# A change to a kernel

A Trainium2 kernel in raw Bass. Each change is traced through the code before it is run; then its result is given, and at the end why.

## The inputs

From the reference program:

~~~python
D_MODEL = 1024
BATCH = 1
SEQ = 512
DEPTH = 1
DEC_BATCH = 8
DEC_SEQ = 4
PAST_LEN = 2048
PAGE_SIZE = 128
CONV_W = D_MODEL // 2
CONV_K = 3
HEAD_DIM = 64
N_HEADS = (D_MODEL // 2) // HEAD_DIM
N_KV = 2
GROUP = N_HEADS // N_KV
ATT_W = N_HEADS * HEAD_DIM
KV_W = N_KV * HEAD_DIM
WINDOW = 128
Q_BLOCK = WINDOW
ATT_SCALE = HEAD_DIM ** -0.5
N_BRANCH = 2
IN_W = 3 * CONV_W + ATT_W + 2 * KV_W + N_BRANCH * D_MODEL
N_EXPERTS = 32
TOP_K = 4
D_FF = D_MODEL
SWIGLU_ALPHA = 1.702
SWIGLU_LIMIT = 7.0
MOE_BLOCK = 128
PLE_DIM = 256
RMS_EPS = 1e-5
kernel_name = "hybrid_gated_conv_swa_moe_step"
_drawn_inputs = setup_inputs
def setup_inputs(seed: int = 0) -> dict:
    key = jax.random.key(seed)
    ks = jax.random.split(key, 32)
    f32 = jnp.float32
    wb = min(WINDOW, PAST_LEN)
    nrm = lambda k, shape, s: jax.random.normal(k, shape, f32) * s
    gain = lambda k, shape: 1.0 + 0.01 * jax.random.normal(k, shape, f32)
    return {
        "x_prompt": nrm(ks[0], (BATCH, SEQ, D_MODEL), 1.0),
        "x_sample": nrm(ks[1], (DEC_BATCH, DEC_SEQ, D_MODEL), 1.0),
        "state_conv": nrm(ks[2], (DEPTH, DEC_BATCH, CONV_K - 1, CONV_W), 0.5),
        "cache_k": nrm(ks[3], (DEPTH, DEC_BATCH, wb, N_KV, HEAD_DIM), 1.0),
        "cache_v": nrm(ks[4], (DEPTH, DEC_BATCH, wb, N_KV, HEAD_DIM), 1.0),
        "p_prompt": nrm(ks[5], (DEPTH, BATCH, SEQ, PLE_DIM), 1.0),
        "p_sample": nrm(ks[6], (DEPTH, DEC_BATCH, DEC_SEQ, PLE_DIM), 1.0),
        "g_mix": gain(ks[7], (DEPTH, D_MODEL)),
        "w_in": nrm(ks[8], (DEPTH, D_MODEL, IN_W), D_MODEL ** -0.5),
        "conv_w": nrm(ks[9], (DEPTH, CONV_K, CONV_W), CONV_K ** -0.5),
        "sinks": nrm(ks[10], (DEPTH, N_HEADS), 0.5),
        "w_branch": nrm(ks[11], (DEPTH, N_BRANCH, CONV_W, D_MODEL), CONV_W ** -0.5),
        "w_out": nrm(ks[12], (DEPTH, D_MODEL, D_MODEL), D_MODEL ** -0.5),
        "g_ffn": gain(ks[13], (DEPTH, D_MODEL)),
        "w_router": nrm(ks[14], (DEPTH, D_MODEL, N_EXPERTS), D_MODEL ** -0.5),
        "b_router": nrm(ks[15], (DEPTH, N_EXPERTS), 0.01),
        "w_up": nrm(ks[16], (DEPTH, N_EXPERTS, D_MODEL, 2 * D_FF), D_MODEL ** -0.5),
        "b_up": nrm(ks[17], (DEPTH, N_EXPERTS, 2 * D_FF), 0.01),
        "w_down": nrm(ks[18], (DEPTH, N_EXPERTS, D_FF, D_MODEL), D_FF ** -0.5),
        "b_down": nrm(ks[19], (DEPTH, N_EXPERTS, D_MODEL), 0.01),
        "g_ple": gain(ks[20], (DEPTH, D_MODEL)),
        "w_ple_gate": nrm(ks[21], (DEPTH, D_MODEL, D_MODEL), D_MODEL ** -0.5),
        "w_ple": nrm(ks[22], (DEPTH, PLE_DIM, D_MODEL), PLE_DIM ** -0.5),
        "g_final": gain(ks[23], (D_MODEL,)),
    }
def setup_inputs(seed=0):
    import zlib
    import numpy as np
    out = dict(_drawn_inputs(seed))
    spreads = {}
    factors = {'b_up': 8.0, 'b_down': 8.0, 'g_ple': 200.0, 'g_final': 196.224}
    for name, (base, spread) in spreads.items():
        noise = np.random.default_rng([zlib.crc32(name.encode()), seed]).standard_normal(out[name].shape)
        drawn = base * np.exp(spread * noise) if base else spread * noise
        out[name] = __import__('jax').numpy.asarray(drawn.astype(out[name].dtype))
    for name, factor in factors.items():
        out[name] = (out[name] * factor).astype(out[name].dtype)
    return out
~~~

## The kernel

This version passes the check below. Parts that the changes do not touch are left out, as marked.

~~~python
import math
from contextlib import ExitStack
import numpy as np
import concourse.bass as bass
from concourse import mybir
F32 = mybir.dt.float32
F32R = mybir.dt.float32r
I32 = mybir.dt.int32
U32 = mybir.dt.uint32
ALU = mybir.AluOpType
ACT = mybir.ActivationFunctionType
AX_X = mybir.AxisListType.X
P = 128
# ... lines 14 to 18 left out
T = SEQ + TS
# ... lines 20 to 33 left out
NEXP, TOPK = 32, 4
# ... lines 35 to 37 left out
ALPHA, LIMIT = 1.702, 7.0
SILU_MAX = ALPHA * LIMIT / (1.0 + math.exp(-ALPHA * LIMIT))
SLOPE = [2.0 ** (-8.0 * (h + 1) / NH) for h in range(NH)]
CH = 2048
PP_ORDER = [0, 4, 1, 2, 3]
PP_BANK = [2, 1, 4, 1, 4]
BIAS_SLOT = [3, 0, 3, 3, 3]
GATE_SLOT = [1, 0, 1, 0, 1]
RAW_MIX = 4
SPL_MIX = 2
SETS = 3
CAP = 32 * SETS
LAPS = (T - 1) // CAP
LB = 256
Z_CHUNKS = 9
PAIRS = 4
BR_CHUNKS = 3 * PAIRS
WO_CHUNKS = 4
KH = KT // 2
WO_OF = [[0, 2], [1, 3]]
ORDER = [4, 0, 1, 2, 3]
AT = [ORDER.index(i) for i in range(NT)]
# ... lines 60 to 70 stand in the diff
KROWS = 1024
PLE_CHUNKS = 4
def tiles_after(c):
    return 2 * (c + 1)
TB = tiles_after(Z_CHUNKS + BR_CHUNKS - 1) + NT
ROUT = 8
FILL0 = 8
FILL = 8
FILL1 = 5
X_SLOT = [0, 1, 2, 2, 3]
R0S = 5
def build(nc, A, O):
    with ExitStack() as ctx:
        def sem(name):
            return ctx.enter_context(nc.semaphore(name))
        SB0 = (nc.sbuf_base + 31) // 32 * 32
        nc.alloc_sbuf_tensor("slab", [P, 212800 // 4], F32)
        def at(name, shape, dt, off):
            n = int(np.prod(shape[1:])) * 4
            assert off + n <= 212800, (name, off + n)
            return nc.alloc_sbuf_tensor_at(name, shape, dt, offset=SB0 + off)
        CB = CH * 4
        raw2 = [at(f"raw_pair{q}", [P, 2 * CH], F32, 2 * q * CB) for q in range(BLK // 2)]
        raw = [raw2[s // 2][:, CH * (s % 2):CH * (s % 2) + CH] for s in range(BLK)]
        wh = [at(f"wh{s}", [P, CH], F32R, (4 + s if s < 2 else 10) * CB) for s in range(3)]
        wl = [at(f"wl{s}", [P, CH], F32R, (6 + s if s < 2 else 11) * CB) for s in range(3)]
        XA, XB = 8 * CB, 10 * CB
        R0 = 12 * CB
        R1 = R0 + 2 * KT * T * 4
        R2 = R1 + 2 * KT * T * 4
# ... lines 101 to 103 left out
        yTh = at("yTh", [P, 2 * CT, T], F32R, R1)
        yTl = at("yTl", [P, 2 * CT, T], F32R, R1 + KT * T * 4)
        xin = at("xin", [P, NT, D], F32, R1)
        brow = at("brow", [NEXP, 3 * D], F32, R1 + NT * D * 4)
# ... lines 108 to 116 left out
        strow = at("strow", [16, CW], F32, R1 + 32768)
# ... lines 118 to 126 left out
        qTl = at("qTl", [P, CT, SEQ], F32R, R1 + KT * T * 4)
        kTh = at("kTh", [P, SEQ], F32R, R1)
        kTl = at("kTl", [P, SEQ], F32R, R1 + T * 4)
# ... lines 130 to 139 left out
        wo_h = [wh[1], wh[2], wh[0], at("wo_h3", [P, CH], F32R, 8 * CB)]
        wo_l = [wl[1], wl[2], wl[0], at("wo_l3", [P, CH], F32R, 9 * CB)]
        hrow = at("hrow", [P, NT, D], F32, R0)
        mrow = at("mrow", [P, 2, D], F32, R1)
        gffn = at("gffn", [P, D], F32, R1 + 20480)
        wr = at("wr", [P, KT, NEXP], F32, R1 + 24576)
        brt = at("brt", [P, NEXP], F32, R1 + 25600)
        hTf = at("hTf", [P, 2, KT * P], F32, R1 + 26112)
        gfc = at("gfc", [P, KT], F32, R1 + 34304)
        lgp = at("lgp", [P, 2, P], F32, R1 + 18432)
# ... lines 150 to 162 left out
        key = at("key", [P, NT * TOPK], F32, off); off += (NT * TOPK * 4 + 31) // 32 * 32
        slot = at("slot", [P, NT * TOPK], F32, off); off += (NT * TOPK * 4 + 31) // 32 * 32
        mask = at("mask", [P, NT, NEXP], F32, off); off += (NT * NEXP * 4 + 31) // 32 * 32
        before = at("before", [P, NT, NEXP], F32, off); off += (NT * NEXP * 4 + 31) // 32 * 32
        all4 = at("all4", [P, 4, NEXP], F32, R2 + 12672)
        over = at("over", [P, 2], F32, off); off += (32 + 31) // 32 * 32
        pos = at("pos", [P, 2], F32, off); off += (32 + 31) // 32 * 32
        oh16 = at("oh16", [P, 2, MAXOVER], F32, R0 + 34304)
        ohk = at("ohk", [P, 2, MAXOVER], F32, R0 + 34048)
        kov = at("kov", [P, 2], F32, R0 + 34240)
        keyc = at("keyc", [P, 1], F32, off); off += 32
        place = at("place_of", [P, 1], F32, off); off += 32
        past = at("past", [P, 1], F32, off); off += 32
        smal = at("smal", [P, 1], F32, off); off += 32
        cnt2 = at("cnt2", [P, 1], F32, off); off += 32
        flag = at("flag", [P, NT * TOPK], F32, off); off += (NT * TOPK * 4 + 31) // 32 * 32
        flag0 = at("flag0", [P, NT * TOPK], F32, off); off += (NT * TOPK * 4 + 31) // 32 * 32
        tabE = at("tabE", [1, 64], I32, off); off += (256 + 31) // 32 * 32
        tabN = at("tabN", [1, 8], I32, off); off += (32 + 31) // 32 * 32
        assert off <= R0 + 26624
        ahead2 = at("ahead_pair", [P, 2 * CH], F32, R1 + 8192)
        ahead = [ahead2[:, 0:CH], ahead2[:, CH:], at("ahead_last", [P, CH], F32, R0 + 26624)]
# ... lines 185 to 190 stand in the diff
        acT2 = at("acT2", [P, 2 * SETS, P], F32, R0 + 8192)
        yrow = at("yrow", [P, D], F32, R0 + 12288)
        Bsel = at("Bsel", [P, NT * TOPK, NB], F32, R2)
        iota = at("iota", [P, P], F32, R2 + 4352)
        rank1 = at("rank1", [P, NT * TOPK, P], F32, R0)
        entry = at("entry", [P, NT * TOPK, 2, NB], F32, R0 + 10240)
        blk = at("blk", [P, NB], F32, R2 + 12416)
        padi = at("padi", [P, NB], F32, R2 + 4864)
        which = at("which", [P, NB], F32, R2 + 7168)
        plain = at("plain", [P, NB], F32, R2 + 7424)
        dstf = at("dstf", [P, NB], F32, R2 + 7680)
        turn = at("turn", [P, P], F32, R2 + 13312)
        bup = at("bup", [8, 512], F32R, R2 + 5120)
        bsel = at("bsel", [8, SETS, P], F32R, R2 + 35328)
        bself = at("bself", [8, SETS * P], F32, R1 + 16384)
        hot0 = at("hot0", [P, NT, P], F32, R2 + 7168)
        ent0 = at("ent0", [P, NT], F32, R2 + 9728)
        pad0 = at("pad0", [P, 1], F32, R2 + 9760)
        hot1 = at("hot1", [P, NT, P], F32, R2 + 9792)
        ent1 = at("ent1", [P, NT], F32, R2 + 12352)
        pad1 = at("pad1", [P, 1], F32, R2 + 12384)
        bd3 = at("bd3", [3 * NEXP, D], F32R, R2 + 13824)
# ... lines 213 to 217 left out
        pl_h = at("pl_h", [P, CH], F32R, R1 + 8192)
        pl_l = at("pl_l", [P, CH], F32R, 3 * CB)
# ... lines 220 to 223 left out
        hq = [at(f"hq{i}", [P, WF[i]], F32, R1 + (0, 4096, 24576, 28672, 32768)[i]) for i in range(NT)]
# ... lines 225 to 241 left out
        gate_r = [at("gate_r0", [P, CH], F32, R1 + 16384), raw[4], raw[5], raw[8]]
        gate_l = [at(f"gate_l{g}", [P, CH], F32R, o) for g, o in enumerate((R1 + 16384, 4 * CB, 5 * CB, 8 * CB))]
        gate_h = [at(f"gate_h{g}", [P, CH], F32R, o) for g, o in enumerate((R1 + 8192, 6 * CB, 7 * CB, 9 * CB))]
# ... lines 245 to 286 left out
        bsel2f = at("bsel2f", [8, SBANKS, P], F32, R1 + 6144)
        bsel2 = at("bsel2", [8, SBANKS, P], F32R, R1 + 7168)
# ... lines 289 to 302 left out
        landed = [sem(f"landed{s}") for s in range(BLK)]
# ... lines 304 to 372 left out
        order_step = sem("order_step")
        tab_done = sem("tab_done")
        rows_out = [sem("rows_out_even"), sem("rows_out_odd")]
        pool_set = sem("pool_set")
        ent_done = sem("ent_done")
        rank_hot = sem("rank_hot")
        row0_step = sem("row0_step")
        row1_step = sem("row1_step")
        row_mm = sem("row_mm")
        hot_done = sem("hot_done")
        row_step = sem("row_step")
        io_in = sem("io_in")
        bup_in = sem("bup_in")
        bd_in = sem("bd_in")
        b_one = sem("b_one")
        gsum_done = sem("gsum_done")
        gs_hi = sem("gs_hi")
        gs_lo = sem("gs_lo")
        gs_tr = sem("gs_tr")
        gs_ev = sem("gs_ev")
        bd_mm = sem("bd_mm")
        h_add = sem("h_add")
        h_out = sem("h_out")
        gathered = sem("gathered")
        ahead_in = sem("ahead_in")
        xh_done = sem("xh_done")
        lin_done = sem("lin_done")
        silu_done = sem("silu_done")
        act_rows = sem("act_rows")
        ah_done = sem("ah_done")
        y_done = sem("y_done")
        y_side = sem("y_side")
        yn_done = sem("yn_done")
        scattered = sem("scattered")
        zeroed = sem("zeroed")
        y_in = sem("y_in")
        pair_sum = sem("pair_sum")
        y_add = sem("y_add")
        p_in = sem("p_in")
        ple_in = sem("ple_in")
        pl_hi = sem("pl_hi")
        pl_lo = sem("pl_lo")
        pick_in = sem("pick_in")
        picked = sem("picked")
        yh_done = sem("yh_done")
        yl_done = sem("yl_done")
        gf_in = sem("gf_in")
        gf4_in = sem("gf4_in")
        nlo_half = sem("nlo_half")
        nhi_half = sem("nhi_half")
# ... lines 423 to 444 left out
        used = [7, 6, 6, 6] + [0] * 8
        lead = [1, 1, 1] + [0] * 9
        def small_block(i):
            return isinstance(i, int) and i in SMALL
# ... lines 449 to 453 left out
        def _(sp):
            for i in range(NT):
# ... lines 456 to 460 left out
                if i == 2:
                    sp.dma_start(raw[0][:], A["w_mix"][0]).then_inc(landed[0], 16)
            for c in range(1, RAW_MIX):
                sp.dma_start(raw[c][:], A["w_mix"][c]).then_inc(landed[c], 16)
# ... lines 465 to 480 left out
            for c in range(RAW_MIX, NM):
                sp.wait_ge(split_done, c - RAW_MIX + 1)
                sp.dma_start(raw[c % RAW_MIX][:], A["w_mix"][c]).then_inc(landed[c % RAW_MIX], 16)
# ... lines 484 to 514 left out
            w_up, w_dn = A["w_up_pairs"], A["w_down_pairs"]
            def one(w, e, l):
                part = w[e, l // 2, :, CH * (l % 2):CH * (l % 2) + CH]
                return part if isinstance(e, int) else part.rearrange("e p n -> (e p) n")
            sp.wait_ge(split_done, 22)
            sp.dma_start(raw[1][:], one(w_up, 0, 1)).then_inc(landed[1], 16)
# ... lines 521 to 524 left out
            sp.dma_start(raw[3][:], A["w_ple_chunks"][0]).then_inc(ple_in, 16)
            sp.wait_ge(split_done, NM)
            sp.dma_start(raw[0][:], one(w_up, 0, 0)).then_inc(landed[0], 16)
            for n, i in enumerate(ORDER):
                if n == 0:
                    sp.wait_ge(tr_done, NT + 1)
                    sp.dma_start(raw[2][:], one(w_up, 0, 2)).then_inc(landed[2], 16)
                    sp.wait_ge(tiles_done, TB - NT + 1)
                    for m in (5, 7):
                        sp.dma_start(raw[m][:], one(w_up, 0, m)).then_inc(landed[m], 16)
                    for m in (10, 11):
                        sp.dma_start(raw[m][:], one(w_dn, 0, m - UPC)).then_inc(landed[m], 16)
                if n == NT - 1:
                    sp.wait_ge(tiles_done, TB)
                    sp.dma_start(iota[:], A["c_iota"]).then_inc(io_in, 16)
                    sp.dma_start(turn[:], A["c_turn"]).then_inc(io_in, 16)
                    sp.dma_start(bself[:], A["c_bsel"]).then_inc(io_in, 16)
                    for m in (4, 6):
                        sp.dma_start(raw[m][:], one(w_up, 0, m)).then_inc(landed[m], 16)
                rows = slice(P * i, P * i + ROWS[i])
                sp.wait_ge(wo_ev, n + 1)
                if i < NT - 1:
                    sp.dma_start(h_dram[rows], hrow[:, i, :]).then_inc(h_out, 16)
                else:
                    for j in range(4):
                        sp.dma_start(h_dram[rows, QD * j:QD * j + QD], hrow[TS * j:TS * j + TS, i, 0:QD]).then_inc(h_out, 16)
                sp.wait_ge(m_done, n + 1)
                if i < NT - 1:
                    sp.dma_start(m_dram[rows], mrow[:, n % 2, :]).then_inc(rows_out[n % 2], 16)
                else:
                    for j in range(4):
                        sp.dma_start(m_dram[rows, QD * j:QD * j + QD], mrow[TS * j:TS * j + TS, n % 2, 0:QD]).then_inc(rows_out[0], 16)
            sp.wait_ge(b_out, 32)
            for j in range(2):
# ... lines 559 to 573 stand in the diff
                return sp.value_load(tabE[0:1, bass.ds(i, 1)], min_val=0, max_val=NEXP - 1)
            def body(i, first):
                e_cur, e_prev = expert_of(i), expert_of(i - 1)
                sp.wait_ge(tiles_done, TB + 1 if first else TB + 12 * i - 15)
                for j in range(2):
                    sp.dma_start(bup[4 * j:4 * j + 4].bitcast(F32),
                                 bs_dram[bass.ds(e_cur, 1), j, 0:2 * FF].rearrange("e (q n) -> (e q) n", n=512)).then_inc(bup_in, 16)
                stash = isinstance(i, int) and i == STASH
                for q in range((UPC if first else BLK) // 2):
                    l = 2 * q
# ... lines 584 to 589 stand in the diff
                    if first:
                        src = w_up[1, q]
                    elif l < UPC:
                        src = w_up[bass.ds(e_cur, 1), q].rearrange("e p n -> (e p) n")
                    else:
                        src = w_dn[bass.ds(e_prev, 1), q - UPC // 2].rearrange("e p n -> (e p) n")
                    sp.dma_start(raw2[q][:], src).then_inc(landed[l], 16)
            body(1, True)
            body(2, False)
            end = sp.value_load(tabN[0:1, 0:1], min_val=NEXP, max_val=NEXP + MAXOVER)
            nb = sp.value_load(tabN[0:1, 1:2], min_val=NEXP - PEEL, max_val=NEXP + MAXOVER - PEEL) + PEEL
            for i in range(3, PEEL):
                body(i, False)
            with sp.Fori(PEEL, STASH) as i:
                body(i, False)
            body(STASH, False)
            body(STASH + 1, False)
            sp.dma_start(gpc[:], A["g_ple_cols"]).then_inc(gf_in, 16)
            sp.dma_start(gate_r[0][:], A["w_ple_chunks"][1]).then_inc(ple_in, 16)
            with sp.Fori(STASH + 2, end) as i:
                body(i, False)
            e_prev = sp.value_load(tabE[0:1, bass.ds(nb - 1, 1)], min_val=0, max_val=NEXP - 1)
            for l in range(DNC):
                sp.wait_ge(tiles_done, TB + 12 * nb - 16 + l + 1)
                sp.dma_start(raw[l][:], one(w_dn, bass.ds(e_prev, 1), l)).then_inc(landed[l], 16)
# ... lines 615 to 618 left out
            sp.dma_start(gate_r[1][:], A["w_ple_chunks"][2]).then_inc(landed[4], 16)
            sp.wait_ge(tiles_done, TB + 12 * nb - 10)
            sp.dma_start(gate_r[2][:], A["w_ple_chunks"][3]).then_inc(landed[5], 16)
# ... lines 622 to 630 left out
            sp.dma_start(gate_r[3][:], A["w_ple_chunks"][4]).then_inc(landed[8], 16)
# ... lines 632 to 662 left out
        def _(pool):
# ... lines 664 to 684 left out
            pool.wait_ge(rows_out[1], 32)
            pool.wait_ge(rows_out[0], 96)
# ... lines 687 to 693 left out
            nb = pool.value_load(tabN[0:1, 1:2], min_val=NEXP - PEEL, max_val=NEXP + MAXOVER - PEEL) + PEEL
            pool.wait_ge(row_step, 11)
            for b in range(2, PEEL + 1):
                pool.wait_ge(xh_done, b)
                count = SCAP if b in SMALL else CAP
# ... lines 699 to 701 left out
                if b >= 3:
# ... lines 703 to 706 left out
                    count = SCAP if b - 3 in SMALL else CAP
                    rows_to(dsti[0:count, b - 3:b - 2], count)
            with pool.Fori(PEEL, last) as i:
# ... lines 710 to 725 left out
        def _(act):
            def round_chunk(s, slot, land):
                act.wait_ge(landed[s], land)
                nc.scalar.activation(wh[slot][:], raw[s][:], ACT.Copy).then_inc(rounded, 1)
# ... lines 730 to 733 left out
            def round_wo(g):
# ... lines 735 to 737 left out
                elif g == 1:
                    act.wait_ge(conv_out, 32)
                elif g == 2:
# ... lines 741 to 743 left out
                act.wait_ge(landed[c % RAW_MIX], 16 * mix_uses(c))
                nc.scalar.activation(wo_h[g][:], raw[c % RAW_MIX][:], ACT.Copy).then_inc(rounded, 1)
# ... lines 746 to 776 left out
            def z_copy(n):
# ... lines 778 to 781 left out
                elif n < 6:
# ... lines 783 to 869 left out
            for dp in range(PAIRS):
# ... lines 871 to 887 left out
                for u in range(2):
# ... lines 889 to 896 left out
                    elif u == 0:
# ... lines 898 to 904 left out
            def moe_stat(i):
                w, n = WF[i], AT[i]
                act.wait_ge(wo_ev, n + 1)
                if n >= 2:
                    act.wait_ge(rows_out[n % 2], rows_before[n])
# ... lines 910 to 915 left out
            def m_copy(i, hf=0):
# ... lines 917 to 920 left out
                elif n > 2:
# ... lines 922 to 926 left out
                elif i < NT - 2:
# ... lines 928 to 937 left out
            nc.scalar.activation(pl_h[:], raw[3][:], ACT.Copy).then_inc(pl_hi, 1)
# ... lines 939 to 974 left out
            act.wait_ge(io_in, 48)
# ... lines 976 to 979 left out
            nc.scalar.activation(xT[:].rearrange("p (b k) n -> p b (k n)", b=2), ps[:, 6:8, 0:4 * CAP], ACT.Copy).then_inc(xh_done, 1)
            pp_copy(4)
            nc.scalar.activation(std[:, 7:8], epsb[:], ACT.Silu)
            act.wait_ge(rows_out[1], 32)
            act.wait_ge(rows_out[0], 96)
            silu(0, TB + 8)
            def body(i, first):
                if not first:
# ... lines 988 to 991 left out
            act.wait_ge(io_in, 64)
            nc.scalar.activation(bsel2[:], bsel2f[:], ACT.Copy).then_inc(b_rnd, 1)
            body(1, True)
            for i in range(2, PEEL):
                body(i, False)
            last = act.value_load(tabN[0:1, 2:3], min_val=NEXP - 1, max_val=NEXP + MAXOVER - 1)
            nb = act.value_load(tabN[0:1, 1:2], min_val=NEXP - PEEL, max_val=NEXP + MAXOVER - PEEL) + PEEL
            with act.Fori(PEEL, last) as i:
                body(i, False)
            def round_ple(g):
# ... lines 1002 to 1004 left out
                else:
                    act.wait_ge(landed[(4, 5, 8)[g - 2]], (16 * nb + 16, 32, 16 * nb)[g - 2])
# ... lines 1007 to 1110 left out
        def _(dve):
            def split(cnt, s, slot):
                dve.wait_ge(rounded, cnt)
                nc.vector.tensor_tensor(wl[slot][:], raw[s][:], wh[slot][:].bitcast(F32), ALU.subtract)\
# ... lines 1115 to 1117 left out
            def split_wo(g):
                c = Z_CHUNKS + BR_CHUNKS + g
                dve.wait_ge(rounded, c + 1)
                nc.vector.tensor_tensor(wo_l[g][:], raw[c % RAW_MIX][:], wo_h[g][:].bitcast(F32), ALU.subtract)\
# ... lines 1122 to 1380 left out
            def route(i):
# ... lines 1382 to 1395 left out
                one = oneh[:, TOPK * i:TOPK * i + TOPK, :]
                nc.vector.tensor_tensor(one, io32[:].unsqueeze(1).broadcast_to([P, TOPK, NEXP]),
                                        topf[:, i, :].unsqueeze(2).broadcast_to([P, TOPK, NEXP]), ALU.is_equal)\
                  .then_inc(r_step, 1)
                dve.wait_ge(r_step, b + 6)
                nc.vector.tensor_reduce(mask[0:r, i, :], one[0:r].rearrange("p k e -> p e k"), AX_X, ALU.add).then_inc(r_step, 1)
# ... lines 1402 to 1413 left out
            nc.vector.tensor_tensor(pl_l[:], raw[3][:], pl_h[:].bitcast(F32), ALU.subtract).then_inc(pl_lo, 1)
            add_out(ORDER[0])
            for n, i in enumerate(ORDER):
# ... lines 1417 to 1422 left out
            dve.wait_ge(io_in, 48)
            dve.wait_ge(rk_mm, 1)
            earlier = ps[:, 0, 0:NT * NEXP].rearrange("p (i e) -> p i e", e=NEXP)
            nc.vector.tensor_tensor(hot0[:], turn[:].unsqueeze(1).broadcast_to([P, NT, P]),
                                    earlier[:, :, 0].unsqueeze(2).broadcast_to([P, NT, P]), ALU.is_equal).then_inc(hot_done, 1)
            nc.vector.tensor_tensor(ent1[:], mask[:, :, 1], tok1[:].rearrange("p (i k) -> p i k", k=TOPK)[:, :, 0], ALU.mult)
            nc.vector.tensor_tensor(hot1[:], turn[:].unsqueeze(1).broadcast_to([P, NT, P]),
                                    earlier[:, :, 1].unsqueeze(2).broadcast_to([P, NT, P]), ALU.is_equal).then_inc(hot_done, 1)
# ... lines 1431 to 1437 left out
            nc.vector.scalar_tensor_tensor(out=pad0[:], in0=ps[:, 7, 0:1], scalar=0.0, in1=padr[:], op0=ALU.is_equal,
# ... lines 1439 to 1451 left out
            nc.vector.tensor_scalar(perm[:], io32[:], place[:, 0:1], code[:, 0:1], ALU.is_equal, ALU.mult).then_inc(order_step, 1)
            nc.vector.tensor_scalar(past[:], place[:], SMALL[0] - 0.5, None, ALU.is_ge).then_inc(order_step, 1)
            dve.wait_ge(order_step, 6)
            nc.vector.scalar_tensor_tensor(out=smal[:], in0=place[:], scalar=SMALL[-1] + 0.5, in1=past[:], op0=ALU.is_lt,
# ... lines 1456 to 1458 left out
                                           op1=ALU.add).then_inc(order_step, 1)
            dve.wait_ge(order_step, 8)
            nc.vector.tensor_tensor(over[:], cnt2[:].broadcast_to([P, 2]), code[:, 1:3], ALU.is_gt).then_inc(r_step, 1)
            dve.wait_ge(r_step, b + 4)
            nc.vector.tensor_tensor(kov[:], over[:], code[:, 3:5], ALU.mult).then_inc(r_step, 1)
            dve.wait_ge(h_out, 16 * NST)
            every = [P, NT, TOPK, NEXP]
            before_me = earlier.unsqueeze(2).broadcast_to(every)
            nc.vector.tensor_tensor(rank1[:, :, 0:NEXP].rearrange("p (i k) e -> p i k e", k=TOPK),
                                    oneh[:].rearrange("p (i k) e -> p i k e", k=TOPK), before_me, ALU.mult).then_inc(r_step, 1)
            dve.wait_ge(r_step, b + 6)
            nc.vector.tensor_reduce(rk0[:], rank1[:, :, 0:NEXP], AX_X, ALU.add).then_inc(r_step, 1)
            dve.wait_ge(order_mm, 1)
            nc.vector.tensor_copy(blk[:, 0:NEXP], ps[:, 3, 208:208 + NEXP]).then_inc(order_step, 1)
            dve.wait_ge(rk_mm, 2)
            nc.vector.tensor_copy(pos[:], ps[:, 6, 4:6]).then_inc(r_step, 1)
            dve.wait_ge(r_step, b + 8)
            for c in range(2):
                nc.vector.tensor_scalar(oh16[:, c, :], io16[:], pos[:, c:c + 1], over[:, c:c + 1], ALU.is_equal, ALU.mult)
                ins = nc.vector.tensor_scalar(ohk[:, c, :], io16[:], pos[:, c:c + 1], kov[:, c:c + 1], ALU.is_equal, ALU.mult)
            ins.then_inc(r_step, 1)
# ... lines 1480 to 1495 stand in the diff
                nc.vector.scalar_tensor_tensor(out=lap[:], in0=rk0[:], scalar=float(CAP * j), in1=lap[:], op0=ALU.is_ge,
                                               op1=ALU.add).then_inc(r_step, 1)
            dve.wait_ge(r_step, b + 14)
            nc.vector.scalar_tensor_tensor(out=key[:], in0=lap[:], scalar=float(NEXP), in1=topf[:].rearrange("p i k -> p (i k)"),
                                           op0=ALU.mult, op1=ALU.add).then_inc(r_step, 1)
            nc.vector.scalar_tensor_tensor(out=slot[:], in0=lap[:], scalar=float(-CAP), in1=rk0[:], op0=ALU.mult, op1=ALU.add)\
              .then_inc(r_step, 1)
            dve.wait_ge(rk_mm, 3)
            nc.vector.tensor_scalar(blk[:, NEXP:NB], ps[:, 3, P:P + MAXOVER], -1.0, None, ALU.add).then_inc(r_step, 1)
            nc.vector.tensor_copy(tabE[:, 0:NEXP], ps[0:1, 3, 208:208 + NEXP])
            nc.vector.tensor_copy(tabE[:, NEXP:NEXP + MAXOVER], ps[0:1, 3, 0:MAXOVER])
            nc.vector.tensor_scalar(tabN[:, 0:1], ps[0:1, 3, 64:65], float(NEXP), None, ALU.add)
            nc.vector.tensor_scalar(tabN[:, 2:3], ps[0:1, 3, 64:65], float(NEXP - 1), None, ALU.add)
            nc.vector.tensor_scalar(tabN[:, 1:2], ps[0:1, 3, 64:65], float(NEXP - PEEL), None, ALU.add).then_inc(tab_done, 1)
            def small_slots():
                each = CAP // 16
                dve.wait_ge(r_step, b + 16)
# ... lines 1513 to 1539 stand in the diff
                pairs = [P, NT * TOPK, NB]
                nc.vector.tensor_tensor(Bsel[:], blk[:].unsqueeze(1).broadcast_to(pairs), key[:].unsqueeze(2).broadcast_to(pairs),
                                        ALU.is_equal).then_inc(r_step, 1)
                dve.wait_ge(r_step, b + 19)
                nc.vector.tensor_tensor(entry[:, :, 0, :], Bsel[:], tok1[:].unsqueeze(2).broadcast_to(pairs), ALU.mult)
                gates = ev[:].rearrange("p i k -> p (i k)").unsqueeze(2).broadcast_to(pairs)
                nc.vector.tensor_tensor(entry[:, :, 1, :], Bsel[:], gates, ALU.mult).then_inc(ent_done, 1)
            def second_rows():
                dve.wait_ge(row_mm, 2)
                nc.vector.scalar_tensor_tensor(out=pad1[:], in0=ps[:, 3, 200:201], scalar=0.0, in1=padr[:], op0=ALU.is_equal,
                                               op1=ALU.mult).then_inc(row1_step, 1)
                dve.wait_ge(row1_step, 1)
                nc.vector.scalar_tensor_tensor(out=ius[:], in0=ps[:, 3, 200:201], scalar=-1.0, in1=pad1[:], op0=ALU.add,
                                               op1=ALU.add).then_inc(row1_step, 1)
            def slot_hots(tiles):
                for i in tiles:
                    mine = slice(TOPK * i, TOPK * i + TOPK)
                    nc.vector.tensor_tensor(rank1[:, mine, :], turn[:].unsqueeze(1).broadcast_to([P, TOPK, P]),
                                            slot[:, mine].unsqueeze(2).broadcast_to([P, TOPK, P]), ALU.is_equal).then_inc(rank_hot, 1)
            def slot_table():
                dve.wait_ge(row_mm, 3)
                nc.vector.tensor_scalar(gcol[:, 0:NB], ps[:, 4, NB:2 * NB], 1.0 / ALPHA, None, ALU.mult).then_inc(row_step, 1)
# ... lines 1562 to 1570 left out
                nc.vector.scalar_tensor_tensor(out=padi[:], in0=code, scalar=0.0, in1=padr[:].broadcast_to([P, NB]),
                                               op0=ALU.is_equal, op1=ALU.mult).then_inc(row_step, 1)
# ... lines 1573 to 1633 left out
            def body(i, first):
                if not first:
# ... lines 1636 to 1640 left out
                turn_x(xT, i + 1, TB + 12 * i + 4)
                swiglu(i)
            body(1, True)
            for i in range(2, PEEL):
                body(i, False)
            last = dve.value_load(tabN[0:1, 2:3], min_val=NEXP - 1, max_val=NEXP + MAXOVER - 1)
            nb = dve.value_load(tabN[0:1, 1:2], min_val=NEXP - PEEL, max_val=NEXP + MAXOVER - PEEL) + PEEL
            with dve.Fori(PEEL, last) as i:
# ... lines 1649 to 1667 left out
            for i in range(NT):
                r = ROWS[i]
                ins = nc.vector.tensor_scalar(Sel[:, P * i:P * i + r], iota[:, 0:r], float(P * i), idxf[:, 0:1], ALU.add, ALU.is_equal)
# ... lines 1671 to 1795 left out
        def _(pe):
            mmul = nc.tensor.matmul
            def three(out, ah, al, bh, bl, first, last):
                mmul(out, ah, bh, start=first, stop=False)
# ... lines 1800 to 1860 left out
            def z_free(c):
                def wait(u):
# ... lines 1863 to 1865 left out
                    elif n < 10:
# ... lines 1867 to 1872 left out
            def scores(n):
# ... lines 1874 to 1881 left out
                for pair in ((2, 4), (3, 5), (0, 6), (1, 7)):
                    if pair[0] == 0 and n:
                        pe.wait_ge(at_yl, n)
                    for q, k, first, last in ((qTh, kTh, True, False), (qTh, kTl, False, False), (qTl, kTh, False, True)):
                        for h in pair:
                            half = slice(HD * (h // GRP), HD * (h // GRP) + HD)
                            ins = mmul(ps[:, 4 + h // 2, 256 * (h % 2) + lo:256 * (h % 2) + 256], q[half, h % GRP, tok],
                                       k[half, keys], start=first, stop=last)
# ... lines 1890 to 2175 left out
            def small_up(k, xT, w):
# ... lines 2177 to 2180 left out
                for b in range(SBANKS):
                    for j, g, q in small_groups(b):
                        ins = mmul(ps[32 * j:32 * j + 32, b, :], xT[:, k, 32 * g:32 * g + 32], w[:, 512 * q:512 * q + 512],
                                   start=False, stop=(k == UPC - 1))
                ins.then_inc(tiles_done, 1)
            def small_down(acT, c, slot):
                nk = 2 * SBANKS
                for k in (2 * c, 2 * c + 1):
                    for b in range(SBANKS):
                        for j, g, q in small_groups(b):
                            first = SCAP * (k // nk) + 32 * g
                            ins = mmul(ps[32 * j:32 * j + 32, 3 + b, 0:LB], acT[:, k % nk, first:first + 32],
                                       raw[slot][:, D * (k % 2) + LB * q:D * (k % 2) + LB * q + LB],
                                       start=(k == 0), stop=(k == KT - 1))
                ins.then_inc(tiles_done, 1)
            def up_chunk(k, xT, w):
                if k == 0:
                    for b in range(SETS):
                        mmul(ps[:, b, :], bsel[:, b, :], bup[:], start=True, stop=False)
                for b in range(SETS):
                    for j, g, q in groups(b):
                        ins = mmul(ps[32 * j:32 * j + 32, b, :], xT[:, k, 32 * g:32 * g + 32], w[:, 512 * q:512 * q + 512],
                                   start=False, stop=(k == UPC - 1))
                ins.then_inc(tiles_done, 1)
            def down_chunk(acT, c, slot, bank=3):
                for k in (2 * c, 2 * c + 1):
                    for b in range(SETS):
                        for j, g, q in groups(b):
                            side = 2 * SETS
                            a = acT[:, k, 32 * g:32 * g + 32] if k < side else acT[:, 2 * g + k - side, CAP:P]
                            ins = mmul(ps[32 * j:32 * j + 32, bank + b, 0:LB], a, raw[slot][:, D * (k % 2) + LB * q:D * (k % 2) + LB * q + LB],
# ... lines 2212 to 2217 left out
                mmul(ps[0:1, 3, 64:65], ones[:, 0:1], over[:, c:c + 1], start=(c == 0), stop=(c == 1))
            for c in range(2):
                ins = mmul(ps[:, 3, P:P + MAXOVER], ones[:], ohk[:, c, :], start=(c == 0), stop=(c == 1))
            ins.then_inc(rk_mm, 1)
            def slot_rows(tiles):
                for i in tiles:
                    r = ROWS[i]
                    pe.wait_ge(rank_hot, i + 1)
                    for k in range(TOPK):
                        n = TOPK * i + k
                        ins = mmul(ps[:, 4, 0:2 * NB], rank1[0:r, n, :], entry[0:r, n].rearrange("p c b -> p (c b)"),
                                   start=(n == 0), stop=(n == NT * TOPK - 1))
                if i == NT - 1:
                    ins.then_inc(row_mm, 1)
            project_ple(4)
            pe.wait_ge(gathered, 16)
            for k in range(KT):
                ins = nc.tensor.transpose(ps[:, 6 + k // 4, CAP * (k % 4):CAP * (k % 4) + CAP], xg[0:CAP, P * k:P * k + P],
                                          ident[0:CAP, 0:CAP])
            ins.then_inc(tr_done, 1)
            pe.wait_ge(pp_ev, 4)
            pe.wait_ge(tab_done, 1)
            pe.wait_ge(row1_step, 2)
            hold(8, ps[:, 3, 0:P])
            for k in range(UPC):
                pe.wait_ge(landed[k], 16 * used[k] + 16)
                if k == 0:
# ... lines 2245 to 2251 stand in the diff
            def body(i, first, late=False):
                stash = isinstance(i, int) and i == STASH
# ... lines 2254 to 2261 stand in the diff
                        pe.wait_ge(bup_in, 32 * i + 32)
                        pe.wait_ge(lin_done, SETS * i)
                        pe.wait_ge(xh_done, i + 1)
                    if small_block(i):
                        small_up(l, xT, raw[l])
                    else:
                        up_chunk(l, xT1 if first else xT, ahead[l] if stash and l < 3 else raw[l])
                pe.wait_ge(ah_done, i)
                if first:
                    pe.wait_ge(row_step, 11)
                else:
                    pe.wait_ge(y_done, i - 1)
                    pe.wait_ge(y_side, i - 1)
                for c in range(DNC):
                    if first or c % 2 == 0:
                        pe.wait_ge(landed[UPC + c], 16 * i)
                    if small_block(i - 1):
                        small_down(acT, c, UPC + c)
                    else:
                        down_chunk(acT, c, UPC + c)
            body(1, True)
            for i in range(2, PEEL):
                body(i, False)
            end = pe.value_load(tabN[0:1, 0:1], min_val=NEXP, max_val=NEXP + MAXOVER)
            nb = pe.value_load(tabN[0:1, 1:2], min_val=NEXP - PEEL, max_val=NEXP + MAXOVER - PEEL) + PEEL
            with pe.Fori(PEEL, STASH) as i:
                body(i, False)
            body(STASH, False)
            with pe.Fori(STASH + 1, end) as i:
                body(i, False, True)
            pe.wait_ge(lin_done, SETS * nb)
            pe.wait_ge(gs_lo, 1)
            for i in range(NT):
                r = ROWS[i]
                ins = nc.tensor.transpose(slot2(3)[0:3 * NEXP, P * i:P * i + r], gs3[0:r, i, :].bitcast(F32), ident[0:r, 0:r])
# ... lines 2297 to 2303 stand in the diff
                    pe.wait_ge(h_add, 1 if t == 2 else t)
                if t == NT - 1:
                    for j in range(4):
                        mmul(ps[TS * j:TS * j + TS, 6, 0:QD], gT3[:, SEQ:T].bitcast(F32),
                             bd3[:, QD * j:QD * j + QD].bitcast(F32), start=True, stop=False)
                    return
                for n in range(2):
                    mmul(ps[:, 2 * BIAS_SLOT[t] + n, :], gT3[:, P * t:P * t + P], bd3[:, 512 * n:512 * n + 512], start=True, stop=False)
            def last_rows(t):
                if t == NT - 1:
                    for y in (yh, yl):
                        for j in range(4):
                            ins = mmul(ps[TS * j:TS * j + TS, 6, 0:QD], Sel[0:CAP, SEQ:T].bitcast(F32),
                                       y[0:CAP, QD * j:QD * j + QD].bitcast(F32), start=False, stop=(y is yl))
                    ins.then_inc(bd_mm, 1)
                    return
                for n in range(2):
                    for y in (yh, yl):
                        if t == 0:
                            if n == 0 and y is yl:
                                pe.wait_ge(y_done, nb - 1)
                                pe.wait_ge(y_side, nb - 1)
# ... lines 2326 to 2349 left out
            def gates_of(i):
# ... lines 2351 to 2367 left out
                elif i:
                    pe.wait_ge(g_sig, 2 * (i - 1))
                for at_g, g in enumerate((0, 2, 1, 3) if i else range(4)):
# ... lines 2371 to 2416 left out
def kernel(**inputs):
# ... lines 2418 to 2428 left out
    def chunk(w, c):
        return w[:, c].reshape(KT, P, 256).transpose(1, 0, 2).reshape(P, CH)
# ... lines 2431 to 2434 left out
    def quarter(w, kh, ch):
        return w[512 * kh:512 * kh + 512, 512 * ch:512 * ch + 512].reshape(KH, P, 512).transpose(1, 0, 2).reshape(P, CH)
    mix += [quarter(w_out, kh, ch) for ch in range(2) for kh in range(2)]
    arrays["w_mix"] = np.ascontiguousarray(np.stack(mix))
    ple = [a["w_ple"][0].reshape(2, P, D).transpose(1, 0, 2).reshape(P, CH)]
    ple += [quarter(a["w_ple_gate"][0], kh, ch) for kh in range(2) for ch in range(2)]
    arrays["w_ple_chunks"] = np.ascontiguousarray(np.stack(ple))
    arrays["w_up_pairs"] = np.ascontiguousarray(
        a["w_up"][0].reshape(NEXP, UPC // 2, 2, P, CH).transpose(0, 1, 3, 2, 4).reshape(NEXP, UPC // 2, P, 2 * CH))
    arrays["w_down_pairs"] = np.ascontiguousarray(
        a["w_down"][0].reshape(NEXP, DNC // 2, 4, P, D).transpose(0, 1, 3, 2, 4).reshape(NEXP, DNC // 2, P, 2 * CH))
# ... lines 2446 to 2453 left out
    A = {n: nc.dram_tensor(n, v.shape, mybir.dt.from_np(v.dtype), kind="ExternalInput").ap() for n, v in arrays.items()}
# ... lines 2455 to 2458 left out
def constants():
# ... lines 2460 to 2491 left out
    out = {
# ... lines 2493 to 2497 left out
        "c_kbase": np.broadcast_to(base, (P, NEXP)), "c_bsel2": bsel2.reshape(8, SBANKS * P),
# ... lines 2499 to 2501 left out
~~~

## The check

Each version is built for the chip and then run in the instruction-level simulator with its race detector on. The run must end, and the outputs must be finite and agree with the reference within bounds. A version can fail by a data race, a semaphore race, a deadlock, NaN or inf, wrong values, a read of memory that it has not written, or a refusal by the build. The simulator fills memory that was never written with NaN and refuses most reads of bytes that still belong to an earlier tile.

## Change 1, to the kernel above

~~~diff
--- before.py
+++ after.py
@@ -60,11 +60,11 @@
 NM = Z_CHUNKS + BR_CHUNKS + WO_CHUNKS
 UPC, DNC = 8, 4
 BLK = UPC + DNC
-PEEL = 6
-SMALL = (2, 3)
+PEEL = 8
+SMALL = (2, 3, 4, 5)
 SCAP, SBANKS = 64, 2
 SPIN = 3
-STASH = 7
+STASH = 9
 MAXOVER = (T * TOPK - NEXP) // CAP
 NB = NEXP + MAXOVER
 ROWS_DUMP = T + P
@@ -185,6 +185,7 @@
         xT = at("xT", [P, KT, CAP], F32, R1 + 24576)
         xT1 = at("xT1", [P, KT, CAP], F32, R1 + 27648)
         xg = at("xg", [P, D], F32, R2 + 13824)
+        tmp3 = at("tmp3", [P, CH], F32, R1)
         gl = at("gl", [P, 2, SETS, LB], F32, R1)
         arow = at("arow", [P, SETS * LB], F32, R0)
         acT = at("acT", [P, 2 * SETS, P], F32, R0 + 4096)
@@ -559,15 +560,16 @@
                 sp.dma_start(bup[4 * j:4 * j + 4].bitcast(F32), bs_dram[0, j, 0:2 * FF].rearrange("(q n) -> q n", n=512)).then_inc(bup_in, 16)
             for c in (0, 1):
                 sp.dma_start(raw[UPC + c][:], one(w_dn, 0, c)).then_inc(landed[UPC + c], 16)
+            sp.wait_ge(rows_out[0], 96)
+            sp.wait_ge(rows_out[1], 32)
+            sp.dma_start(tmp3[:], one(w_up, 0, 3)).then_inc(landed[3], 16)
             sp.wait_ge(pp_mm, NT)
-            sp.dma_start(raw[3][:], one(w_up, 0, 3)).then_inc(landed[3], 16)
+            sp.dma_start(raw[3][:], one(w_up, 1, 3)).then_inc(landed[3], 16)
             sp.wait_ge(b_rnd, 2)
             sp.wait_ge(tab_done, 1)
             e_ahead = sp.value_load(tabE[0:1, STASH:STASH + 1], min_val=0, max_val=NEXP - 1)
             sp.dma_start(ahead2[:], w_up[bass.ds(e_ahead, 1), 0].rearrange("e p n -> (e p) n")).then_inc(ahead_in, 16)
             sp.dma_start(ahead[2][:], one(w_up, bass.ds(e_ahead, 1), 2)).then_inc(ahead_in, 16)
-            sp.wait_ge(rows_out[1], 32)
-            sp.dma_start(bsel2f[:].rearrange("r b m -> r (b m)"), A["c_bsel2"]).then_inc(io_in, 16)
             def expert_of(i):
                 if isinstance(i, int) and i < 2:
                     return i
@@ -584,6 +586,10 @@
                     if stash and q == 0:
                         continue
                     sp.wait_ge(tiles_done, TB + l + 2 if first else TB + 12 * i - 16 + l + 2)
+                    if first and q == 1:
+                        sp.dma_start(raw[2][:], one(w_up, 1, 2)).then_inc(landed[2], 16)
+                        sp.dma_start(bsel2f[:].rearrange("r b m -> r (b m)"), A["c_bsel2"]).then_inc(io_in, 16)
+                        continue
                     if stash and q == 1:
                         sp.dma_start(raw[3][:], one(w_up, bass.ds(e_cur, 1), 3)).then_inc(landed[3], 16)
                         continue
@@ -1480,16 +1486,17 @@
             experts = topf[:].rearrange("p i k -> p (i k)")
             dve.wait_ge(order_step, 9)
             nc.vector.tensor_scalar(flag0[:], experts, blk[:, SMALL[0]:SMALL[0] + 1], None, ALU.is_equal).then_inc(order_step, 1)
-            dve.wait_ge(order_step, 10)
-            nc.vector.scalar_tensor_tensor(out=flag[:], in0=experts, scalar=blk[:, SMALL[1]:SMALL[1] + 1], in1=flag0[:],
-                                           op0=ALU.is_equal, op1=ALU.add).then_inc(order_step, 1)
-            dve.wait_ge(order_step, 11)
+            for n, (a, b2) in enumerate(((flag0, flag), (flag, flag0), (flag0, flag))):
+                dve.wait_ge(order_step, 10 + n)
+                nc.vector.scalar_tensor_tensor(out=b2[:], in0=experts, scalar=blk[:, SMALL[n + 1]:SMALL[n + 1] + 1], in1=a[:],
+                                               op0=ALU.is_equal, op1=ALU.add).then_inc(order_step, 1)
+            dve.wait_ge(order_step, 13)
             nc.vector.scalar_tensor_tensor(out=flag0[:], in0=rk0[:], scalar=float(SCAP), in1=flag[:], op0=ALU.is_ge, op1=ALU.mult)\
               .then_inc(order_step, 1)
-            dve.wait_ge(order_step, 12)
+            dve.wait_ge(order_step, 14)
             nc.vector.scalar_tensor_tensor(out=rk0[:], in0=flag0[:], scalar=float(CAP - SCAP), in1=rk0[:], op0=ALU.mult, op1=ALU.add)\
               .then_inc(order_step, 1)
-            dve.wait_ge(order_step, 13)
+            dve.wait_ge(order_step, 15)
             nc.vector.tensor_scalar(lap[:], rk0[:], float(CAP), None, ALU.is_ge).then_inc(r_step, 1)
             for j in range(2, LAPS + 1):
                 dve.wait_ge(r_step, b + 8 + j)
@@ -1513,27 +1520,27 @@
                 nc.vector.scalar_tensor_tensor(out=flag0[:], in0=lap[:], scalar=0.0, in1=flag[:], op0=ALU.is_equal, op1=ALU.mult)\
                   .then_inc(order_step, 1)
                 nc.vector.tensor_scalar(turned[:], slot[:], 1.0 / each, 0.5 / each - 0.5, ALU.mult, ALU.add).then_inc(order_step, 1)
-                dve.wait_ge(order_step, 15)
+                dve.wait_ge(order_step, 17)
                 nc.vector.tensor_scalar(turned[:], turned[:], ROUND, None, ALU.add).then_inc(order_step, 1)
                 nc.vector.scalar_tensor_tensor(out=moved[:], in0=slot[:], scalar=15.0, in1=flag0[:], op0=ALU.mult, op1=ALU.mult)\
                   .then_inc(order_step, 1)
-                dve.wait_ge(order_step, 16)
+                dve.wait_ge(order_step, 18)
                 nc.vector.scalar_tensor_tensor(out=turned[:], in0=turned[:], scalar=-ROUND, in1=flag0[:], op0=ALU.add, op1=ALU.mult)\
                   .then_inc(order_step, 1)
-                dve.wait_ge(order_step, 18)
+                dve.wait_ge(order_step, 20)
                 nc.vector.scalar_tensor_tensor(out=moved[:], in0=turned[:], scalar=float(1 - 16 * each), in1=moved[:], op0=ALU.mult,
                                                op1=ALU.add).then_inc(order_step, 1)
-                dve.wait_ge(order_step, 19)
+                dve.wait_ge(order_step, 21)
                 nc.vector.tensor_scalar(flag0[:], flag0[:], -float(SPIN), float(SPIN), ALU.mult, ALU.add).then_inc(order_step, 1)
                 nc.vector.tensor_scalar(turned[:], topf[:].rearrange("p i k -> p (i k)"), -1.0, 0.0, ALU.add, ALU.max).then_inc(order_step, 1)
-                dve.wait_ge(order_step, 21)
+                dve.wait_ge(order_step, 23)
                 nc.vector.tensor_tensor(turned[:], turned[:], flag0[:], ALU.mult).then_inc(order_step, 1)
                 nc.vector.tensor_tensor(slot[:], slot[:], moved[:], ALU.add).then_inc(order_step, 1)
-                dve.wait_ge(order_step, 23)
+                dve.wait_ge(order_step, 25)
                 nc.vector.tensor_tensor(slot[:], slot[:], turned[:], ALU.add).then_inc(order_step, 1)
-                dve.wait_ge(order_step, 24)
+                dve.wait_ge(order_step, 26)
                 nc.vector.tensor_scalar(moved[:], slot[:], float(CAP), -float(CAP), ALU.is_ge, ALU.mult).then_inc(order_step, 1)
-                dve.wait_ge(order_step, 25)
+                dve.wait_ge(order_step, 27)
                 nc.vector.tensor_tensor(slot[:], slot[:], moved[:], ALU.add).then_inc(r_step, 1)
             def slot_entries():
                 dve.wait_ge(r_step, b + 18)
@@ -2245,7 +2252,7 @@
                     pe.wait_ge(b_rnd, 2)
                     pe.wait_ge(bup_in, 32)
                     pe.wait_ge(xh_done, 1)
-                up_chunk(k, xT, raw[k])
+                up_chunk(k, xT, tmp3 if k == 3 else raw[k])
             pe.wait_ge(pp_ev, NT)
             pe.wait_ge(ent_done, 1)
             slot_rows(range(NT))
@@ -2254,8 +2261,8 @@
                 for l in range(UPC):
                     if stash and l < 3:
                         pe.wait_ge(ahead_in, 32)
-                    elif stash and l == 3:
-                        pe.wait_ge(landed[3], 16 * used[3] + 32)
+                    elif l == 3 and (first or stash):
+                        pe.wait_ge(landed[3], 16 * used[3] + (32 if first else 48))
                     elif l % 2 == 0:
                         pe.wait_ge(landed[l], 16 * (used[l] - (lead[l] if late else 0)) + 16 * i + 16)
                     if l == 0:
@@ -2297,7 +2304,7 @@
             ins.then_inc(gs_tr, 1)
             pe.wait_ge(ah_done, nb)
             for c in range(DNC):
-                pe.wait_ge(landed[c], 16 * used[c] + (32, 48)[c // 2] if c % 2 else 16 * (used[c] - lead[c]) + 16 * nb + 16)
+                pe.wait_ge(landed[c], 16 * used[c] + (32, 64)[c // 2] if c % 2 else 16 * (used[c] - lead[c]) + 16 * nb + 16)
                 down_chunk(acT2, c, c, 0)
             def bias_rows(t):
                 if t >= 2:
~~~

### Trace

1. The diff, hunk by hunk.
   - Constants: PEEL 6 to 8, SMALL (2,3) to (2,3,4,5), STASH 7 to 9.
   - New buffer `tmp3`, [P, 2048] F32 at R1.
   - SP prologue: waits on `rows_out`, loads expert 0 chunk 3 into `tmp3` on `landed[3]`, then expert 1 chunk 3 into `raw[3]` on `landed[3]`. The early `bsel2f` load goes.
   - SP body(1): q == 1 loads only `raw[2]` on `landed[2]`, then `bsel2f` on `io_in`.
   - DVE: two more steps in the flag chain; later `order_step` waits rise by 2.
   - PE: block 0 chunk 3 reads `tmp3`; the `landed[3]` thresholds change in block 1, in the stash block and in the last down chunks.

2. Place of `tmp3`. CB is 8192 and R0 is 98304. T is 544 (512 prompt rows and 32 sample rows), so R1 = 98304 + 2*8*544*4 = 133120. `tmp3` covers R1 to R1+8192, well under 212800. It lies over `mrow` (2*1024*4 = 8192), `gl` (6144 bytes), `bsel2f` (R1+6144 to 7168) and `bsel2` (R1+7168 to 8192). `ahead2` and `pl_h` start at R1+8192, so they only touch its edge.

3. Is `mrow` still being read when `tmp3` is loaded? Its rows leave by DMAs on `rows_out`: n = 0 and 2 give 32 on the even semaphore and n = 4 gives four times 16, in all 96; n = 1 and 3 give 32 on the odd one. `sp.wait_ge(rows_out[0], 96)` and `sp.wait_ge(rows_out[1], 32)` are those full totals. The printed reads of `mrow` are closed. Further readers in left-out lines cannot be checked.

4. Who overwrites `tmp3` before PE reads it? ACT's `silu(0, TB + 8)` names a tile count at which all eight block 0 chunks are done, while `tmp3` is finished at TB+4. The printed body does not show the `gl` writer itself. `bsel2f` now follows `sp.wait_ge(tiles_done, TB + l + 2 ...)` with l = 2, so TB+4: chunks 0 to 3 have finished and `tmp3` is dead. ACT copies to `bsel2` only after `io_in` reaches 64, later still. No overlap remains there.

5. Could the later `bsel2f` load deadlock? ACT waits for `io_in` 64 after `silu(0, ...)`; SP needs only block 0 tiles and the earlier `b_rnd` 2. PE's block 0 needs `b_rnd` 2 as before. No cycle appears in the printed lines. The three older `io_in` loads make 48, which is waited for whole, and DVE has passed 48 before `tab_done`, which SP awaits before the fourth load. The fourth cannot fill in for one of them.

6. The DVE chain. `flag0` brings `order_step` to 10. The three trips wait for 10, 11, 12 and write `flag`, `flag0`, `flag`, taking the count to 11, 12, 13. The sum ends in `flag`, which the next line multiplies after a wait for 13. The next two results bring 14 and 15; `lap` waits for 15. In `small_slots`, two increments give 17, the next two 19, then 20, 21, 23, 25, 26, 27; the waits 17, 18, 20, 21, 23, 25, 26, 27 are each old value plus 2. The 18 wait needs the first of the pair, as 16 did. This chain is consistent. Whether left-out lines wait on `order_step` is not printed.

7. The peel. PE and DVE bodies run as Python integers for i = 2 to 7, so `small_block(i)` sees 2 to 5 and `small_block(i - 1)` is reached at up to i = 6. Pool runs b = 2 to 8, and b - 3 reaches 5. All four small blocks are covered. `Fori(PEEL, STASH)` is `Fori(8, 9)`, one trip. `e_ahead` reads `tabE[9]`, consistent with STASH.

8. Totals on `landed[3]`. `used[3]` is 6, so the base is 96. The `tmp3` load makes 112, the `raw[3]` load 128, the stash load 144, the last down load 160. PE waits 16*6+16 = 112 in block 0, 96+32 = 128 in block 1, 96+48 = 144 at the stash, and 96+64 = 160 at the end. As totals these agree. For `landed[2]`, body(1) still adds 16 through the `raw[2]` load, and the odd chunk 3 of later pairs rides on it.

9. Totals are not identity, so the question is whether the 112 wait can be met only by the `tmp3` load. SP issues
   `sp.dma_start(tmp3[:], one(w_up, 0, 3)).then_inc(landed[3], 16)`, then `sp.wait_ge(pp_mm, NT)`, then
   `sp.dma_start(raw[3][:], one(w_up, 1, 3)).then_inc(landed[3], 16)`.
   Nothing between them waits on `landed[3]`. `pp_mm`, by its name and place, counts PLE projections, and `project_ple(4)` stands on PE before the block 0 loop that contains `pe.wait_ge(landed[k], 16 * used[k] + 16)`. So that wait on PE cannot hold back the second load; the second may start while the first is in flight.

10. Does the common SP queue order the increments? The Trainium skill's page "DMA: Bandwidth & Descriptors" states that each of up to 16 engines posts its own +1, that completion is not FIFO per issuing engine, and that two DMAs in flight on one semaphore can let a wait pass before the first has landed. With 128 partitions both use 16 engines: some engines may post +1 for both loads while another has posted for neither, and 112 is reached with part of `tmp3` still old. PE would then multiply those bytes.

11. Does some other wait close it? The pair wait at k = 2 is on `landed[2]`, and `bup_in`, `b_rnd`, `xh_done` concern other transfers. The `pp_ev` wait covers the projections. Before the change only one `raw[3]` load was in flight at that wait: the next one, in body(1), stood behind `tiles_done` TB+4. That guard no longer stands between the two loads on `landed[3]`.

12. Weighing. The space, the `mrow` handover, the `bsel2f` move, the flag chain and the totals hold. The remaining fault is the 112 wait on `landed[3]`, which increments of two unordered loads can meet. A race detector meets it on every schedule, and it precedes any wrong value. The uncertainty is whether the detector takes two loads on the same queue as ordered, and what the left-out lines hold. The forecast is a semaphore race at block 0 chunk 3.

Verdict before the run: it fails with a semaphore race (chance of passing: 22 in 100).

### Result

The version failed with a semaphore race.

~~~text
SemaphoreRace: PE (I-6676) waits for semaphore $103 landed3 >= 112, which can be met by SP (I-430) (incremented it to 112) and also by SP (I-432) (incremented it to 128): on hardware the wait may pass after either.
~~~

## Trying a fix

Steps 9 and 10 found it: I-430 is the `tmp3` load (112), I-432 the `raw[3]` load (128), and I-6676 block 0's `landed[3]` wait for 112. The second load must start after the first lands; one SP wait supplies this and keeps every total.

~~~diff
--- before.py
+++ after.py
@@ -565,4 +565,5 @@
             sp.dma_start(tmp3[:], one(w_up, 0, 3)).then_inc(landed[3], 16)
             sp.wait_ge(pp_mm, NT)
+            sp.wait_ge(landed[3], 16 * used[3] + 16)
             sp.dma_start(raw[3][:], one(w_up, 1, 3)).then_inc(landed[3], 16)
             sp.wait_ge(b_rnd, 2)
~~~

With six earlier uses, SP waits for 112, which only the `tmp3` load can complete; the `raw[3]` increment is then ordered after every increment that PE counts. The load needs nothing from PE once issued, so no deadlock cycle appears, and 128, 144 and 160 stay right. Left-out readers of `mrow` or a hidden count on `order_step` could still fail, but the printed lines point to a pass. Chance of passing: 77 in 100.

The patched version passed the check.

The pass confirms the cure: SP's wait orders the `raw[3]` increment after the `tmp3` ones; the patched version was not run on a chip. It gives up the overlap of those two loads and holds SP's later work behind the first. "The second load must start after the first lands" is too strong: a semaphore of its own for `tmp3` would also do. The left-out lines that the forecast feared caused no failure here.

## Why change 1 failed

The deciding rule is on the Trainium skill's DMA page: two DMAs in flight on one semaphore can let a wait pass before the first has landed. On hardware PE could therefore multiply old bytes of `tmp3`.

In the starting kernel one load filled PE's wait; body(1) then signalled `landed[2]`, and the next `landed[3]` increment was the stash load, behind a `tiles_done` wait past block 0.

The trace in hindsight. The forecast before the run was right, and steps 9 and 10 decided it.

Step 1 is false in "the `landed[3]` thresholds change in block 1": before the change block 1 had no wait on `landed[3]`, so that wait is new.

Step 3 is false in "n = 0 and 2 give 32 on the even semaphore and n = 4 gives four times 16". `ORDER` starts with 4, so n = 0 takes the `else` branch and gives 64, while n = 2 and n = 4 give 16 each; the total 96 stands.

Step 5 is false in "SP needs only block 0 tiles and the earlier `b_rnd` 2": SP also waits for `rows_out`, `pp_mm` and `tab_done` before the `bsel2f` load. The patched version keeps these waits and ended, so no deadlock came of them.

Step 11 misleads in "no longer stands between the two loads on `landed[3]`": the guard did stand before the next load of `raw[3]`, but in the starting kernel that body(1) load signalled `landed[2]`, and the next `landed[3]` load was the stash one. Its "pair wait at k = 2" is also wrong, since block 0's chunk 2 is loaded alone into `raw[2]`.

Step 9 read `pp_mm` from its name; its increments are left out. The failing run settles step 12's doubt: the detector does not treat the completion increments of these two loads, both issued by SP, as ordered. The patched version's pass bears out the totals of step 8, which it keeps.

To carry over. When a change adds a second DMA that increments a semaphore already waited on by total, check each wait that counts only the first load: the second must be issued only after the first has landed or after that wait has passed; matching totals do not show that.
